# A change to a kernel

A Trainium2 kernel in raw Bass for eight cores. Each change is traced through the code before it is run; then its result is given, and at the end why.

## The inputs

From the reference program:

~~~python
D_MODEL = 1024
BATCH = 16
SEQ = 2048
DEPTH = 1
NSA_HEADS = 8
NSA_KV_HEADS = 2
NSA_GROUP = NSA_HEADS // NSA_KV_HEADS
HEAD_DIM = 64
CMP_BLOCK = 32
CMP_STRIDE = 16
CMP_HIDDEN = 256
SEL_BLOCK = 64
SEL_TOPK = 8
WINDOW = 256
WIN_QBLOCK = 128
FORCE_SCORE = 1.0e4
RET_HEADS = 4
RET_QK_DIM = 64
RET_V_DIM = 128
RET_CHUNK = 128
D_FF = 4 * D_MODEL
ROPE_THETA = 10000.0
EPS = 1e-6
NEG_INF = -1.0e30
NSA_Q_DIM = NSA_HEADS * HEAD_DIM
NSA_KV_DIM = NSA_KV_HEADS * HEAD_DIM
NSA_GATE_DIM = 3 * NSA_HEADS
RET_QK_WIDTH = RET_HEADS * RET_QK_DIM
RET_V_WIDTH = RET_HEADS * RET_V_DIM
MIX_WIDTH = NSA_Q_DIM + RET_V_WIDTH
IN_SIZES = [NSA_Q_DIM, NSA_KV_DIM, NSA_KV_DIM, NSA_KV_DIM, NSA_KV_DIM, NSA_KV_DIM, NSA_KV_DIM,
            NSA_GATE_DIM, RET_QK_WIDTH, RET_QK_WIDTH, RET_V_WIDTH, RET_V_WIDTH]
IN_WIDTH = sum(IN_SIZES)
def setup_inputs(seed: int = 0) -> dict:
    key = jax.random.key(seed)
    ks = jax.random.split(key, 16)
    nrm = lambda k, shape, s: jax.random.normal(k, shape, jnp.float32) * s
    L = DEPTH
    return {
        "x": nrm(ks[0], (BATCH, SEQ, D_MODEL), 1.0),
        "ln1_w": 1.0 + nrm(ks[1], (L, D_MODEL), 0.02),
        "w_in": nrm(ks[2], (L, D_MODEL, IN_WIDTH), D_MODEL ** -0.5),
        "q_norm_w": 1.0 + nrm(ks[3], (L, HEAD_DIM), 0.02),
        "k_norm_w": 1.0 + nrm(ks[4], (L, 3, HEAD_DIM), 0.02),
        "cmp_pe_k": nrm(ks[5], (L, CMP_BLOCK, HEAD_DIM), 0.02),
        "cmp_pe_v": nrm(ks[6], (L, CMP_BLOCK, HEAD_DIM), 0.02),
        "cmp_wk1": nrm(ks[7], (L, CMP_BLOCK * HEAD_DIM, CMP_HIDDEN), (CMP_BLOCK * HEAD_DIM) ** -0.5),
        "cmp_wk2": nrm(ks[8], (L, CMP_HIDDEN, HEAD_DIM), CMP_HIDDEN ** -0.5),
        "cmp_wv1": nrm(ks[9], (L, CMP_BLOCK * HEAD_DIM, CMP_HIDDEN), (CMP_BLOCK * HEAD_DIM) ** -0.5),
        "cmp_wv2": nrm(ks[10], (L, CMP_HIDDEN, HEAD_DIM), CMP_HIDDEN ** -0.5),
        "ret_norm_w": 1.0 + nrm(ks[11], (L, RET_HEADS, RET_V_DIM), 0.02),
        "w_out": nrm(ks[12], (L, MIX_WIDTH, D_MODEL), MIX_WIDTH ** -0.5),
        "ln2_w": 1.0 + nrm(ks[13], (L, D_MODEL), 0.02),
        "w_up": nrm(ks[14], (L, D_MODEL, D_FF), D_MODEL ** -0.5),
        "w_down": nrm(ks[15], (L, D_FF, D_MODEL), D_FF ** -0.5),
    }
~~~

## The kernel

This version passes the check below. Parts that the changes do not touch are left out, as marked.

~~~python
from contextlib import ExitStack
import numpy as np
import concourse.bass as bass
import concourse.mybir as mybir
from concourse.bass_utils import run_bass_kernel_spmd
F32 = mybir.dt.float32
BF16 = mybir.dt.bfloat16
ALU = mybir.AluOpType
AF = mybir.ActivationFunctionType
NEG = -30000.0
S = 2048
D = 1024
CH = 512
# ... lines 14 to 30 left out
    half = 32
    inv = (10000.0 ** (-np.arange(half, dtype=np.float32) / half)).astype(np.float32)
    ang = np.arange(S, dtype=np.float32)[:, None] * inv[None, :]
    cos = np.cos(ang).astype(np.float32).T
    sin = np.sin(ang).astype(np.float32).T
# ... lines 36 to 48 left out
    cs = np.arange(127) * 16
# ... lines 50 to 77 left out
def build(NB=2, NCH=NCH_FULL, consts=None):
    nc = bass.Bass("TRN2", target_bir_lowering=False)
    gamma_c = consts["_gamma_c"]
    NT = NB * NCH
    def din(name, shape):
        return nc.dram_tensor(name, list(shape), F32, kind="ExternalInput").ap()
    x_d = din("x", [NB, S, D])
# ... lines 85 to 98 left out
    cd = {k: din(k, v.shape) for k, v in consts.items() if not k.startswith("_")}
    kept_d = nc.dram_tensor("kept", [26, 128, 4096], BF16, kind="Internal").ap()
    out_d = nc.dram_tensor("out", [NB, S, D], F32, kind="ExternalOutput").ap()
    pe, act, dve, pool, sp = nc.tensor, nc.scalar, nc.vector, nc.gpsimd, nc.sync
    with ExitStack() as es:
        def sb(name, shape, dt=F32):
            return es.enter_context(nc.sbuf_tensor("sb_" + name, list(shape), dt))[:]
# ... lines 106 to 113 stand in the diff
        ovl = sb("ovl", [128, 33], BF16)
        selbias = sb("selbias", [128, 16, 32], F32)
        dmatp = sb("dmatp", [128, 4, 128], F32)
# ... lines 117 to 140 left out
        xh = sb("xh", [128, 4, D], F32)
        tokb = sb("tokb", [128, 4, D], BF16)
        T8 = [sb(f"T8_{i}", [128, 8, CH], BF16) for i in range(2)]
        QT = sb("QT", [96, 8, CH], BF16)
        rqxT = sb("rqxT", [64, 4, CH], BF16)
        rkT = sb("rkT", [64, 4, CH], BF16)
        kz = sb("kz", [128, 4, 64], BF16)
        rv = sb("rv", [128, 4, 512], BF16)
# ... lines 149 to 151 left out
        ss = sb("ss", [128, 8 * NT], F32)
        rstd = sb("rstd", [128, 8 * NT], F32)
        sqb = [sb(f"sqb{i}", [128, CH], BF16) for i in range(2)]
# ... lines 155 to 162 stand in the diff
        HT = sb("HT", [128, 2, 64], BF16)
        score = sb("score", [128, 4, 32], F32)
# ... lines 165 to 167 left out
        mneg = sb("mneg", [128, 4, 96], BF16)
        rd = [sb(f"rd{i}", [128, 4], F32) for i in range(2)]
# ... lines 170 to 176 stand in the diff
        stv = sb("stv", [128, 4], F32)
        actT = [sb(f"actT{i}", [128, 4, CH], BF16) for i in range(2)]
        relu_t = sb("relu_t", [128, CH], F32)
# ... lines 180 to 186 stand in the diff
                 "ws_in0", "ws_in1", "ws_in2", "ws_in3", "kept_in0", "kept_in1", "kept_in2", "kept_in3",
                 "kept_out0", "kept_out1", "kept_out2", "kept_out3"]
        sems = {nm: es.enter_context(nc.semaphore(nm)) for nm in names}
        count = dict.fromkeys(names, 0)
        tok = {}
        def up(name, by=1):
            count[name] += by
# ... lines 194 to 215 stand in the diff
        WCOL = [0] * 4 + [1, 2, 3] + [None] * 4
        def rope_dst(n, i):
            t0 = (n % NCH) * CH
# ... lines 219 to 229 left out
        def attention_order(n):
            ci = n % NCH
            pieces = [("ret", n, s, p) for s in range(4) for p in range(9)][::-1]
            pend = []
            pushed = 0
            for g in range(2):
                for stage in ("c", "w", "s"):
                    kts = {"c": [0], "w": list(range(max(0, 4 * ci - 2), 4 * ci + 4)),
                           "s": list(range(4 * ci + 4))}[stage]
                    for r in range(4):
                        for kt in kts:
                            yield (stage + "_score", n, g, r, kt)
                            pend.append((stage, g, r, kt, kt == kts[0], kt == kts[-1]))
                            pushed += 1
                            final = stage == "s" and r == 3 and kt == kts[-1]
                            flush = final or (stage != "s" and r == 3 and kt == kts[-1])
                            while len(pend) > (0 if flush else 2):
                                stg, g_, r_, kt_, first, last = pend.pop(0)
                                yield (stg + "_pv", n, g_, r_, kt_, first, last)
                                if last:
                                    yield ("branch", n, g_, r_, stg)
                                    if pieces:
                                        yield pieces.pop()
                            if pushed % 3 == 0 and pieces:
                                yield pieces.pop()
                    if stage == "c":
                        yield ("topk", n, g)
                    if stage == "w":
                        yield ("maskT", n, g)
# ... lines 259 to 276 stand in the diff
                        yield ("vc", n)
# ... lines 278 to 283 stand in the diff
                            yield ("wfree", (n, "S2"))
                    if k >= 11:
                        yield ("rv", n, 2 * (k - 11))
                        yield ("rv", n, 2 * (k - 11) + 1)
# ... lines 288 to 293 stand in the diff
                for kv in range(2):
                    if n == 0:
                        yield ("bias", kv)
                    yield ("cmp1", n, kv)
# ... lines 298 to 304 stand in the diff
                    yield ("wout", n, t)
                    if t == 3:
# ... lines 307 to 335 stand in the diff
                kind = st[0]
                if kind == "init":
                    pe.wait_ge(*tok["ident"])
                    pe.wait_ge(*tok["init"])
                elif kind == "consts":
                    pe.wait_ge(*tok["const", 0])
# ... lines 342 to 360 stand in the diff
                        b = k % 3
                        w = wslot((n, KEY[k]), "p (kc n) -> p kc n", kc=8)
                        if k in (0, 4, 5, 7):
                            pe.wait_ge(*tok["w", (n, KEY[k])])
                        if k == 0:
                            for t in range(4):
                                pe.wait_ge(*tok["feat", n, "x", t])
# ... lines 368 to 490 left out
                elif kind in ("c_score", "w_score", "s_score"):
# ... lines 492 to 506 left out
                    elif kind == "w_score":
# ... lines 508 to 516 left out
                        if qb == dg + 2:
                            mm = pe.matmul(bank[b][:, qb * 128:(qb + 1) * 128], ident, trigt, start=False, stop=True,
                                           skip_group_check=True)
                    else:
                        dg = kt - 4 * ci
# ... lines 522 to 526 left out
                        if dg >= 0:
                            mm = pe.matmul(bank[b][:, dg * 128:(dg + 1) * 128], ident, trile, start=False, stop=True,
                                           skip_group_check=True)
# ... lines 530 to 532 left out
                elif kind in ("c_pv", "w_pv", "s_pv"):
                    _, n, g, r, kt, first, last = st
# ... lines 535 to 541 stand in the diff
                    pe.wait_ge(*tok["exp", (n, g, r, kt), kind[0]])
# ... lines 543 to 569 left out
                elif kind == "ret":
                    _, n, s, p = st
                    ts_ = slice(s * 128, (s + 1) * 128)
                    if p == 0:
                        b = ring("A")
                        if s == 0:
                            pe.wait_ge(*tok["roped", n, 10])
                        pe.wait_ge(*evac[b])
                        for hr in range(4):
                            mm = pe.transpose(bankh[b][:, hr * 64:(hr + 1) * 64], rkT[:, hr, ts_], ident[0:64, 0:64])
# ... lines 580 to 591 stand in the diff
                        pe.wait_ge(*tok["state_bf", n, s])
                        pe.wait_ge(*tok["rv_rows", n, s])
# ... lines 594 to 600 stand in the diff
                        mm.then_inc(*up("pe_ret"))
                        tok["y", n, s] = b, at("pe_ret")
                    elif p == 4:
                        b = ring("A")
                        pe.wait_ge(*tok["kz", n, s])
                        pe.wait_ge(*evac[b])
                        for hr in range(4):
                            hs = slice(hr * 128, (hr + 1) * 128)
                            mm = pe.matmul(bank[b][0:64, hs], kz[:, hr, :], rv[:, s, hs], start=hr == 0, stop=hr == 3,
                                           skip_group_check=True)
                        mm.then_inc(*up("pe_ret"))
                        tok["kv_new", n, s] = b, at("pe_ret")
                elif kind == "wout":
# ... lines 614 to 627 stand in the diff
                        tok["wlast", (n, f"O{nh}")] = at("pe_wout")
                elif kind == "up":
                    _, n, fc, fs = st
                    w = wslot((n, "U", fc), "p (kc n) -> p kc n", kc=8)
                    b = ring("A")
                    if fs == 0:
                        pe.wait_ge(*tok["w", (n, "U", fc)])
                    if fc == 0 and fs == 0:
                        for t in range(4):
                            pe.wait_ge(*tok["feat", n, "h", t])
                    pe.wait_ge(*evac[b])
                    for kc in range(8):
                        mm = pe.matmul(bank[b], w[:, kc, fs * 128:(fs + 1) * 128], T8[1][:, kc, :],
                                       start=kc == 0, stop=kc == 7, skip_group_check=True)
                    mm.then_inc(*up("pe_up"))
                    tok["up", n, fc, fs] = b, at("pe_up")
                    tok["wlast", (n, "U", fc)] = at("pe_up")
# ... lines 645 to 651 stand in the diff
                    pe.wait_ge(*evac[b])
                    for fs in range(4):
                        mm = pe.matmul(bank[b], actT[fc % 2][:, fs, t * 128:(t + 1) * 128],
                                       w[:, fs, nh * 512:(nh + 1) * 512], start=fs == 0, stop=fs == 3,
                                       skip_group_check=True)
# ... lines 657 to 660 left out
        def act_program():
            slots = 0
            for st in order():
# ... lines 664 to 669 left out
                elif kind == "ln":
                    _, n, what, t = st
                    col = 8 * n + (4 if what == "h" else 0) + t
                    src = xs if what == "x" and n > 0 else xh[:, t, :]
                    if what == "h":
                        act.wait_ge(*tok["res", n, t])
                    elif n > 0:
# ... lines 677 to 685 stand in the diff
                                   scale=1.0 / D).then_inc(*up("act_ln"))
                    act.wait_ge(*at("act_ln"))
                    act.activation(rstd[:, col:col + 1], rstd[:, col:col + 1], AF.Exp,
                                   scale=-0.5).then_inc(*up("act_ln"))
# ... lines 690 to 702 stand in the diff
                        b, ready = tok["proj", n, k]
                        act.wait_ge(*ready)
                        act.activation(sqb[k % 2], bank[b], AF.Square).then_inc(*up("act_proj"))
# ... lines 706 to 832 left out
        def dve_program():
            chains = 0
            for st in order():
# ... lines 836 to 854 left out
                elif kind == "tail":
                    _, n = st
                    if n % NCH == 0:
# ... lines 858 to 860 left out
                        dve.memset(vcw, 0.0).then_inc(*up("dve_proj"))
                        tok["state_bf", n, 0] = at("dve_proj")
                    else:
# ... lines 864 to 868 left out
                        c.then_inc(*up("dve_proj"))
                    tok["tail", n] = at("dve_proj")
                elif kind == "ln":
                    _, n, what, t = st
# ... lines 873 to 891 stand in the diff
                        b, _ready = tok["proj", n, j]
                        dve.wait_ge(*tok["rs", n, j])
                        dve.scalar_tensor_tensor(qnb[j % 3], bank[b], qkw[:, WCOL[j]:WCOL[j] + 1], rstd_t[j % 2],
                                                 ALU.mult, ALU.mult).then_inc(*up("dve_proj"))
                        evac[b] = tok["qn", n, j] = at("dve_proj")
# ... lines 897 to 911 stand in the diff
                            dve.tensor_tensor(u, u, v, ALU.add).then_inc(*up("dve_proj"))
                            dve.wait_ge(*at("dve_proj"))
                            for dst, r0 in rope_dst(n, i):
# ... lines 915 to 921 left out
                        a.then_inc(*up("dve_proj"))
# ... lines 923 to 987 left out
                elif kind == "topk":
# ... lines 989 to 999 left out
                    dve.tensor_scalar(mneg[:, :, 64:96], sctmp, -NEG, NEG, ALU.mult, ALU.add).then_inc(*up("dve_topk"))
                    tok["mneg", n, g] = at("dve_topk")
                elif kind == "ret":
                    _, n, s, p = st
                    y = ysb[s % 2]
                    if p == 0:
                        b, ready = tok["kzT", n, s]
                        dve.wait_ge(*ready)
                        dve.tensor_tensor(kz, bankh[b][:, 0:256].rearrange("p (h d) -> p h d", h=4),
# ... lines 1009 to 1020 stand in the diff
                        dve.wait_ge(*at("dve_ret"))
                        dve.tensor_tensor(stv, stm, stm, ALU.mult).then_inc(*up("dve_ret"))
                        dve.wait_ge(*at("dve_ret"))
                        dve.scalar_tensor_tensor(stv, st1[:, n, s, 4:8], 1.0 / 128, stv, ALU.mult,
                                                 ALU.subtract).then_inc(*up("dve_ret"))
                        tok["var", n, s] = at("dve_ret")
                    elif p == 4:
                        b, ready = tok["kv_new", n, s]
                        dve.wait_ge(*ready)
# ... lines 1030 to 1033 left out
                        a.then_inc(*up("dve_ret"))
# ... lines 1035 to 1037 left out
                        dve.scalar_tensor_tensor(st2, stm, -1.0, stv, ALU.mult, ALU.mult).then_inc(*up("dve_ret"))
                        tok["yscale", n, s] = at("dve_ret")
                    elif p == 8:
# ... lines 1041 to 1045 left out
                        dve.tensor_tensor(tokb[:, s, 512:1024].rearrange("p (h v) -> p h v", h=4), y,
                                          rgs[:, s, :].rearrange("p (h v) -> p h v", h=4),
                                          ALU.mult).then_inc(*up("dve_ret"))
                        tok["ret_out", n, s] = tok["ysb_read", s % 2] = at("dve_ret")
                elif kind == "wout":
                    _, n, t = st
                    dve.wait_ge(*tok["x", n, t])
                    for nh in range(2):
                        b, ready = tok["wout", n, t, nh]
                        dst = xh[:, t, nh * 512:(nh + 1) * 512]
                        dve.wait_ge(*ready)
                        dve.tensor_tensor(dst, dst, bank[b], ALU.add).then_inc(*up("dve_res"))
                        evac[b] = tok["res", n, t] = tok["added", t, nh] = at("dve_res")
                elif kind == "down":
                    _, n, fc, t, nh = st
                    b, ready = tok["down", n, fc, t, nh]
                    dst = xh[:, t, nh * 512:(nh + 1) * 512]
# ... lines 1063 to 1069 stand in the diff
        def pool_program():
            def load(i):
                key = keys[i]
                slot = WS[i % 4]
# ... lines 1074 to 1076 left out
                if kind == "S1":
                    pool.dma_start(wslot(key, "p (kc n) -> p kc n", kc=8), cols(w_in_d, 512, 768)).then_inc(*up(name, 16))
# ... lines 1079 to 1097 left out
            for st in order():
                kind = st[0]
                if kind == "load":
                    pool.dma_start(ident, cd["c_ident"]).then_inc(*up("ident_in", 16))
                    tok["ident"] = at("ident_in")
                    load(0)
                    for dst, key in ((rt, "c_rt"), (onesb, "c_ones"), (cmpmask, "c_cmpmask"),
                                     (trile, "c_trile"), (trigt, "c_trigt"), (ovl, "c_ovl")):
                        pool.dma_start(dst, cd[key]).then_inc(*up("const_sw", 16))
                    for g in range(2):
                        pool.dma_start(ksT[64:96, g, :], cd["c_E"]).then_inc(*up("const_sw", 16))
                    pool.dma_start(pek, pek_d).then_inc(*up("const_sw", 16))
                    pool.dma_start(pev, pev_d).then_inc(*up("const_sw", 16))
                    pool.dma_start(wg, cols(w_in_d, 1280, 1304)).then_inc(*up("const_sw", 16))
                    pool.dma_start(wk2, wk2_d.rearrange("(mh p) d -> p mh d", p=128)).then_inc(*up("const_sw", 16))
                    pool.dma_start(wv2, wv2_d.rearrange("(mh p) d -> p mh d", p=128)).then_inc(*up("const_sw", 16))
                    tok["const", 0] = at("const_sw")
                    for i in range(1, 4):
# ... lines 1116 to 1143 stand in the diff
                        sp.dma_start(dst, src).then_inc(*up("const_in", 16))
                    tok["const", 1] = at("const_in")
# ... lines 1146 to 1184 stand in the diff
            for program in programs:
                next(program)
# ... lines 1187 to 1214 left out
    for ci in range(cores):
# ... lines 1216 to 1219 left out
def kernel(**inputs):
# ... lines 1221 to 1224 left out
    NB = 2
# ... lines 1226 to 1230 left out
~~~

## The check

Each version is built for the chip and then run in the instruction-level simulator with its race detector on. The run must end, and the outputs must be finite and agree with the reference within bounds. A version can fail by a data race, a semaphore race, a deadlock, NaN or inf, wrong values, a read of memory that it has not written, or a refusal by the build. The simulator fills memory that was never written with NaN and refuses most reads of bytes that still belong to an earlier tile.

## Change 1, to the kernel above

~~~diff
--- before.py
+++ after.py
@@ -106,8 +106,7 @@
         ident = sb("ident", [128, 128], BF16)
         rt = sb("rt", [128, 128], BF16)
         onesb = sb("onesb", [128, 128], BF16)
-        cos = sb("cos", [128, S], F32)
-        sin = sb("sin", [128, S], F32)
+        cs = sb("cs", [128, 2, CH], F32)
         cmpmask = sb("cmpmask", [128, S], BF16)
         trile = sb("trile", [128, 128], BF16)
         trigt = sb("trigt", [128, 128], BF16)
@@ -155,8 +154,10 @@
         rstd_t = [sb(f"rstd_t{i}", [128, CH], F32) for i in range(2)]
         qnb = [sb(f"qnb{i}", [128, CH], BF16) for i in range(3)]
         xs = sb("xs", [128, D], F32)
-        t1 = [xs[:, i * CH:(i + 1) * CH] for i in range(2)]
-        ysb = [xs[:, i * 512:(i + 1) * 512].rearrange("p (h v) -> p h v", h=4) for i in range(2)]
+        tokx = sb("tokx", [128, 2, D], BF16)
+        t1y = sb("t1y", [128, 2 * CH], F32)
+        t1 = [t1y[:, i * CH:(i + 1) * CH] for i in range(2)]
+        ysb = [t1y[:, i * 512:(i + 1) * 512].rearrange("p (h v) -> p h v", h=4) for i in range(2)]
         t2 = [sb(f"t2_{i}", [128, CH], F32) for i in range(2)]
         ysq = sb("ysq", [128, 4, 128], BF16)
         PT = [sb(f"PT{i}", [128, CH], BF16) for i in range(4)]
@@ -170,7 +171,7 @@
         rdi = [sb(f"rdi{i}", [128, 4], F32) for i in range(2)]
         ff = [sb(f"ff{i}", [128, 4], F32) for i in range(2)]
         otmp = sb("otmp", [128, 4, 64], F32)
-        innb = [sb(f"innb{i}", [128, 128], BF16) for i in range(4)]
+        innb = sb("innb", [128, 4, 128], BF16)
         st1 = sb("st1", [128, NT, 4, 8], F32)
         st2 = sb("st2", [128, 4], F32)
         stm = sb("stm", [128, 4], F32)
@@ -180,7 +181,7 @@
         WS = [sb(f"WS{i}", [128, 4096], BF16) for i in range(4)]
         bank = [es.enter_context(nc.psum_tensor(f"pb{i}", [128, 512], F32))[:] for i in range(8)]
         bankh = [b.bitcast(BF16) for b in bank]
-        names = ["const_in", "const_sw", "dve_init", "ident_in", "lnw1_in", "x_in0", "x_in1", "x_in2", "x_in3", "xs_in", "x_out",
+        names = ["const_in", "const_sw", "dve_init", "ident_in", "lnw1_in", "x_in0", "x_in1", "x_in2", "x_in3", "xs_in", "x_out0", "x_out1", "x_out2", "x_out3", "cs_in",
                  "pe_ln", "pe_proj", "pe_cmp", "pe_score", "pe_pv", "pe_ret", "pe_wout", "pe_up", "pe_down",
                  "act_ln", "act_proj", "act_cmp", "act_exp", "act_mask", "act_ret", "act_mix", "act_up",
                  "dve_ln", "dve_proj", "dve_cmp", "dve_branch", "dve_topk", "dve_ret", "dve_res",
@@ -194,22 +195,29 @@
             return sems[name], by
         def at(name):
             return sems[name], count[name]
+        def ffn_keys(n):
+            return [(n, "U", 0)] + [k for fc in range(8) for k in ([(n, "U", fc + 1)] if fc < 7 else []) + [(n, "D", fc)]]
         keys = []
         for n in range(NT):
-            keys += [(n, k) for k in ("S0", "S1", "S2", "S3", "S4", "S5", "CK", "CV", "O0", "O1")]
-            for fc in range(8):
-                keys += [(n, "U", fc), (n, "D", fc)]
+            keys += [(n, k) for k in ("S0", "S1", "S2", "S3", "S4", "S5", "CK", "CV")]
+            keys += ffn_keys(n - 1) if n > 0 else []
+            keys += [(n, "O0"), (n, "O1")]
+        keys += ffn_keys(NT - 1)
         item = {k: i for i, k in enumerate(keys)}
-        PER = 26
+        place = {}
+        for k in keys:
+            place.setdefault(k[1:], len(place))
+        fresh = [keys.index((0,) + k[1:]) == i for i, k in enumerate(keys)]
         def width(i):
             return 2048 if keys[i][1] == "S1" else 4096
         def wslot(key, pattern, **kw):
             return WS[item[key] % 4][:, 0:width(item[key])].rearrange(pattern, **kw)
         evac = [None] * 8
-        turn = {"A": 0, "B": 0}
+        BANKS = {"A": (0, 1, 2, 3), "acc": (4, 5), "down": (6, 7), "wout": (4, 5, 6, 7)}
+        turn = dict.fromkeys(BANKS, 0)
         def ring(which):
             turn[which] += 1
-            return (turn[which] - 1) % 5 if which == "A" else 5 + (turn[which] - 1) % 3
+            return BANKS[which][(turn[which] - 1) % len(BANKS[which])]
         NTASK = 11
         KEY = ["S0"] * 4 + ["S1"] + ["S2"] * 2 + ["S3"] * 4
         COL = [0, 128, 256, 384, 0, 0, 256, 0, 128, 256, 384]
@@ -259,18 +267,65 @@
             yield ("mix", n)
             while pieces:
                 yield pieces.pop()
+        def dense_order(n):
+            for fc in range(8):
+                if n > 0:
+                    if fc == 0:
+                        for fs in range(4):
+                            yield ("up", n - 1, 0, fs), 2
+                        yield ("wfree", (n - 1, "U", 0)), 0
+                    if fc < 7:
+                        for fs in range(4):
+                            yield ("up", n - 1, fc + 1, fs), 2
+                        yield ("wfree", (n - 1, "U", fc + 1)), 0
+                if n + 1 < NT:
+                    if 2 <= fc <= 5:
+                        yield ("T", n + 1, "x", fc - 2), 1
+                    if 1 <= fc <= 4:
+                        yield ("ln", n + 1, "x", fc - 1), 1
+                    if fc <= 3:
+                        yield ("xs", n + 1, fc), 0
+                if n > 0:
+                    for t in range(4):
+                        for nh in range(2):
+                            yield ("down", n - 1, fc, t, nh), 1
+                        if fc == 7:
+                            yield ("store", n - 1, t), 0
+                    yield ("wfree", (n - 1, "D", fc)), 0
+        def weight(st, ci):
+            if st[0] in ("c_score", "s_score"):
+                return 4.5 - (max(0, st[4] - 4 * ci) if st[0] == "s_score" else 0)
+            if st[0] == "w_score":
+                dg = st[4] - 4 * ci
+                return min(3, dg + 2) - max(0, dg) + 1.5
+            return {"ret": 2, "topk": 8, "maskT": 6}.get(st[0], 0)
+        def merged(n):
+            attention = list(attention_order(n))
+            dense = list(dense_order(n))
+            all_a = sum(weight(st, n % NCH) for st in attention)
+            all_d = sum(w for _, w in dense)
+            done_a = done_d = 0
+            at_ = 0
+            for st in attention:
+                yield st
+                done_a += weight(st, n % NCH)
+                while at_ < len(dense) and done_d * all_a * 0.95 <= done_a * all_d:
+                    yield dense[at_][0]
+                    done_d += dense[at_][1]
+                    at_ += 1
+            for st, _ in dense[at_:]:
+                yield st
         def order():
             yield ("load",)
             yield ("init",)
+            for t in range(5):
+                if t > 0:
+                    yield ("T", 0, "x", t - 1)
+                if t < 4:
+                    yield ("ln", 0, "x", t)
+            yield ("consts",)
             for n in range(NT):
-                yield ("xload", n)
                 yield ("tail", n)
-                if n == 0:
-                    for t in range(4):
-                        yield ("ln", 0, "x", t)
-                    for t in range(4):
-                        yield ("T", 0, "x", t)
-                    yield ("consts",)
                 for k in range(NTASK + 2):
                     yield ("proj", n, k)
                     if k == 4:
@@ -278,6 +333,8 @@
                     if k in (3, 4, 10):
                         yield ("wfree", (n, KEY[k]))
                     yield ("rope_norm", n, k - 1)
+                    if n > 0 and 3 <= k < 7:
+                        yield ("T", n - 1, "h", k - 3)
                     if 7 <= k < 11:
                         yield ("kvg", n, k - 7)
                         if k == 10:
@@ -288,6 +345,7 @@
                         if k == 12:
                             yield ("wfree", (n, "S4"))
                     yield ("rope", n, k - 2)
+                yield ("cosload", n + 1)
                 for t in range(4):
                     yield ("rg", n, t)
                 yield ("wfree", (n, "S5"))
@@ -298,7 +356,7 @@
                     yield ("wfree", (n, "CK" if kv == 0 else "CV"))
                     yield ("cmp2", n, kv)
                 yield ("cmp3", n)
-                yield from attention_order(n)
+                yield from merged(n)
                 for t in range(4):
                     yield ("T", n, "m", t)
                 for t in range(4):
@@ -307,29 +365,10 @@
                         yield ("wfree", (n, "O0"))
                         yield ("wfree", (n, "O1"))
                     yield ("ln", n, "h", t)
-                    if t >= 1:
-                        yield ("T", n, "h", t - 1)
-                yield ("T", n, "h", 3)
-                for fs in range(4):
-                    yield ("up", n, 0, fs)
-                yield ("wfree", (n, "U", 0))
-                for fc in range(8):
-                    if fc < 7:
-                        for fs in range(4):
-                            yield ("up", n, fc + 1, fs)
-                        yield ("wfree", (n, "U", fc + 1))
-                    if n + 1 < NT:
-                        if 2 <= fc <= 5:
-                            yield ("T", n + 1, "x", fc - 2)
-                        if 1 <= fc <= 4:
-                            yield ("ln", n + 1, "x", fc - 1)
-                        if fc <= 3:
-                            yield ("xs", n + 1, fc)
-                    for t in range(4):
-                        for nh in range(2):
-                            yield ("down", n, fc, t, nh)
-                    yield ("wfree", (n, "D", fc))
-                yield ("store", n)
+            for t in range(4):
+                yield ("T", NT - 1, "h", t)
+            for st, _ in dense_order(NT):
+                yield st
             yield ("end",)
         def pe_program():
             for st in order():
@@ -342,19 +381,17 @@
                     pe.wait_ge(*tok["const", 1])
                 elif kind == "T":
                     _, n, what, t = st
-                    for half in range(2):
-                        b = ring("A")
-                        pe.wait_ge(*tok["rows", n, what, t])
-                        if what == "m":
-                            pe.wait_ge(*tok["ret_out", n, t])
-                        pe.wait_ge(*evac[b])
-                        for j in range(4):
-                            kc = half * 4 + j
-                            mm = pe.transpose(bankh[b][:, j * 128:(j + 1) * 128],
-                                              tokb[:, t, kc * 128:(kc + 1) * 128], ident)
-                        mm.then_inc(*up("pe_ln"))
-                        tok["T", n, what, t, half] = b, at("pe_ln")
-                        tok["rows_read", t] = at("pe_ln")
+                    rows = tokx[:, t % 2, :] if what == "x" else tokb[:, t, :]
+                    b = 7 if what == "h" else ring("A")
+                    pe.wait_ge(*tok["rows", n, what, t])
+                    if what == "m":
+                        pe.wait_ge(*tok["ret_out", n, t])
+                    pe.wait_ge(*evac[b])
+                    for kc in range(8):
+                        mm = pe.transpose(bankh[b][:, kc * 128:(kc + 1) * 128], rows[:, kc * 128:(kc + 1) * 128], ident)
+                    mm.then_inc(*up("pe_ln"))
+                    tok["T", n, what, t] = b, at("pe_ln")
+                    tok["rows_read", t % 2 if what == "x" else 2 + t] = at("pe_ln")
                 elif kind == "proj":
                     _, n, k = st
                     if k < NTASK:
@@ -535,7 +572,7 @@
                     slot, lo, hi = tok["PT", (n, g, r, kt), kind[0]]
                     pt = PT[slot]
                     if first:
-                        tok["acc", n, g, r] = ring("B")
+                        tok["acc", n, g, r] = ring("acc")
                     b = tok["acc", n, g, r]
                     o3 = bank[b][:, 0:260].rearrange("p (q e) -> p q e", q=4)
                     v = {"c_pv": vcmp_aug[:, g, 0:65], "w_pv": vw_aug[:, kt, g, 0:65], "s_pv": vs_aug[:, kt, g, 0:65]}
@@ -580,12 +617,13 @@
                         mm.then_inc(*up("pe_ret"))
                         tok["kzT", n, s] = b, at("pe_ret")
                     elif p == 1:
+                        b = ring("A")
+                        pe.wait_ge(*evac[b])
                         for hr in range(4):
-                            b = ring("A")
-                            pe.wait_ge(*evac[b])
-                            pe.matmul(bank[b][:, 0:128], rkT[:, hr, ts_], rqxT[:, hr, ts_], start=True, stop=True,
-                                      skip_group_check=True).then_inc(*up("pe_ret"))
-                            tok["inner", n, s, hr] = b, at("pe_ret")
+                            mm = pe.matmul(bank[b][:, hr * 128:(hr + 1) * 128], rkT[:, hr, ts_], rqxT[:, hr, ts_],
+                                           start=hr == 0, stop=hr == 3, skip_group_check=True)
+                        mm.then_inc(*up("pe_ret"))
+                        tok["inner", n, s] = b, at("pe_ret")
                     elif p == 2:
                         b = ring("A")
                         pe.wait_ge(*tok["innb", n, s])
@@ -594,7 +632,7 @@
                         pe.wait_ge(*evac[b])
                         for hr in range(4):
                             hs = slice(hr * 128, (hr + 1) * 128)
-                            pe.matmul(bank[b][:, hs], innb[hr], rv[:, s, hs], start=hr == 0, stop=False,
+                            pe.matmul(bank[b][:, hs], innb[:, hr, :], rv[:, s, hs], start=hr == 0, stop=False,
                                       skip_group_check=True)
                             mm = pe.matmul(bank[b][:, hs], rqxT[:, hr, ts_], state_bf[:, hr, :], start=False,
                                            stop=hr == 3, skip_group_check=True)
@@ -614,14 +652,14 @@
                     _, n, t = st
                     for nh in range(2):
                         w = wslot((n, f"O{nh}"), "p (kc n) -> p kc n", kc=8)
-                        b = ring("B")
+                        b = ring("wout")
                         if t == 0:
                             pe.wait_ge(*tok["w", (n, f"O{nh}")])
                         if nh == 0:
                             pe.wait_ge(*tok["feat", n, "m", t])
                         pe.wait_ge(*evac[b])
                         for kc in range(8):
-                            mm = pe.matmul(bank[b], T8[0][:, kc, t * 128:(t + 1) * 128], w[:, kc, :],
+                            mm = pe.matmul(bank[b], T8[1][:, kc, t * 128:(t + 1) * 128], w[:, kc, :],
                                            start=kc == 0, stop=kc == 7, skip_group_check=True)
                         mm.then_inc(*up("pe_wout"))
                         tok["wout", n, t, nh] = b, at("pe_wout")
@@ -645,7 +683,7 @@
                 elif kind == "down":
                     _, n, fc, t, nh = st
                     w = wslot((n, "D", fc), "p (fs n) -> p fs n", fs=4)
-                    b = ring("B")
+                    b = ring("down")
                     if t == 0 and nh == 0:
                         pe.wait_ge(*tok["w", (n, "D", fc)])
                         pe.wait_ge(*tok["actT", n, fc])
@@ -677,9 +715,10 @@
                         act.wait_ge(*tok["xs", n, t])
                     else:
                         act.wait_ge(*tok["x", n, t])
-                    if ("rows_read", t) in tok:
-                        act.wait_ge(*tok["rows_read", t])
-                    act.activation(tokb[:, t, :], src, AF.Square,
+                    slot = t % 2 if what == "x" else 2 + t
+                    if ("rows_read", slot) in tok:
+                        act.wait_ge(*tok["rows_read", slot])
+                    act.activation(tokx[:, t % 2, :] if what == "x" else tokb[:, t, :], src, AF.Square,
                                    accum_out=ss[:, col:col + 1]).then_inc(*up("act_ln"))
                     act.wait_ge(*at("act_ln"))
                     act.activation(rstd[:, col:col + 1], ss[:, col:col + 1], AF.Ln, bias=epsb,
@@ -690,13 +729,11 @@
                     tok["rs1", n, what, t] = at("act_ln")
                 elif kind == "T" and st[2] == "m":
                     _, n, what, t = st
-                    for half in range(2):
-                        b, ready = tok["T", n, what, t, half]
-                        act.wait_ge(*ready)
-                        act.activation(T8[0][:, half * 4:(half + 1) * 4, t * 128:(t + 1) * 128],
-                                       bankh[b][:, 0:512].rearrange("p (j q) -> p j q", j=4),
-                                       AF.Copy).then_inc(*up("act_mix"))
-                        evac[b] = tok["feat", n, what, t] = at("act_mix")
+                    b, ready = tok["T", n, what, t]
+                    act.wait_ge(*ready)
+                    act.activation(T8[1][:, :, t * 128:(t + 1) * 128], bankh[b].rearrange("p (j q) -> p j q", j=8),
+                                   AF.Copy).then_inc(*up("act_mix"))
+                    evac[b] = tok["feat", n, what, t] = at("act_mix")
                 elif kind == "proj":
                     _, n, k = st
                     if k < NTASK and WCOL[k] is not None:
@@ -873,19 +910,16 @@
                     col = 8 * n + (4 if what == "h" else 0) + t
                     src = xs if what == "x" and n > 0 else xh[:, t, :]
                     dve.wait_ge(*tok["rs1", n, what, t])
-                    dve.tensor_scalar(tokb[:, t, :], src, rstd[:, col:col + 1], None, ALU.mult).then_inc(*up("dve_ln"))
+                    dve.tensor_scalar(tokx[:, t % 2, :] if what == "x" else tokb[:, t, :], src, rstd[:, col:col + 1], None, ALU.mult).then_inc(*up("dve_ln"))
                     tok["rows", n, what, t] = at("dve_ln")
                 elif kind == "T" and st[2] != "m":
                     _, n, what, t = st
                     lnw, dst = (lnw1, T8[0]) if what == "x" else (lnw2, T8[1])
-                    for half in range(2):
-                        b, ready = tok["T", n, what, t, half]
-                        dve.wait_ge(*ready)
-                        dve.tensor_tensor(dst[:, half * 4:(half + 1) * 4, t * 128:(t + 1) * 128],
-                                          bankh[b][:, 0:512].rearrange("p (j q) -> p j q", j=4),
-                                          lnw[:, half * 4:(half + 1) * 4].unsqueeze(2).broadcast_to([128, 4, 128]),
-                                          ALU.mult).then_inc(*up("dve_ln"))
-                        evac[b] = tok["feat", n, what, t] = at("dve_ln")
+                    b, ready = tok["T", n, what, t]
+                    dve.wait_ge(*ready)
+                    dve.tensor_tensor(dst[:, :, t * 128:(t + 1) * 128], bankh[b].rearrange("p (j q) -> p j q", j=8),
+                                      lnw.unsqueeze(2).broadcast_to([128, 8, 128]), ALU.mult).then_inc(*up("dve_ln"))
+                    evac[b] = tok["feat", n, what, t] = at("dve_ln")
                 elif kind == "rope_norm":
                     _, n, j = st
                     if 0 <= j < NTASK and WCOL[j] is not None:
@@ -897,15 +931,16 @@
                 elif kind == "rope":
                     _, n, i = st
                     if 0 <= i < NTASK:
-                        t0 = (n % NCH) * CH
                         b, ready = tok["rot", n, i]
                         u, v = t1[i % 2], t2[i % 2]
                         if i >= 2:
                             dve.wait_ge(*tok["roped", n, i - 2])
                         dve.wait_ge(*tok["qn", n, i])
-                        dve.tensor_tensor(u, qnb[i % 3], cos[:, t0:t0 + CH], ALU.mult)
+                        if i == 0:
+                            dve.wait_ge(*tok["cs", n])
+                        dve.tensor_tensor(u, qnb[i % 3], cs[:, 0, :], ALU.mult)
                         dve.wait_ge(*ready)
-                        dve.tensor_tensor(v, bank[b], sin[:, t0:t0 + CH], ALU.mult).then_inc(*up("dve_proj"))
+                        dve.tensor_tensor(v, bank[b], cs[:, 1, :], ALU.mult).then_inc(*up("dve_proj"))
                         evac[b] = at("dve_proj")
                         dve.wait_ge(*at("dve_proj"))
                         if i in (7, 8):
@@ -1009,12 +1044,11 @@
                                           zeta8.unsqueeze(2).broadcast_to([128, 4, 64]), ALU.mult).then_inc(*up("dve_ret"))
                         evac[b] = tok["kz", n, s] = at("dve_ret")
                     elif p == 1:
-                        for hr in range(4):
-                            b, ready = tok["inner", n, s, hr]
-                            dve.wait_ge(*ready)
-                            dve.tensor_tensor(innb[hr], bank[b][:, 0:128], dmatp[:, hr, :],
-                                              ALU.mult).then_inc(*up("dve_ret"))
-                            evac[b] = tok["innb", n, s] = at("dve_ret")
+                        b, ready = tok["inner", n, s]
+                        dve.wait_ge(*ready)
+                        dve.tensor_tensor(innb, bank[b].rearrange("p (h q) -> p h q", h=4), dmatp,
+                                          ALU.mult).then_inc(*up("dve_ret"))
+                        evac[b] = tok["innb", n, s] = at("dve_ret")
                     elif p == 3:
                         dve.wait_ge(*tok["stats", n, s])
                         dve.tensor_scalar(stm, st1[:, n, s, 0:4], 1.0 / 128, None, ALU.mult).then_inc(*up("dve_ret"))
@@ -1063,7 +1097,7 @@
                     dve.wait_ge(*ready)
                     dve.wait_ge(*tok["added", t, nh])
                     dve.tensor_tensor(dst, dst, bank[b], ALU.add).then_inc(*up("dve_res"))
-                    evac[b] = tok["added", t, nh] = tok["done", n] = at("dve_res")
+                    evac[b] = tok["added", t, nh] = tok["done", n, t] = at("dve_res")
                 yield
         def cols(w, a, b):
             return w[:, a:b].rearrange("(kc p) n -> p kc n", p=128)
@@ -1116,28 +1150,36 @@
                         load(i)
                 elif kind == "wfree":
                     i = item[st[1]] + 4
-                    if i < PER:
+                    if i < len(keys) and fresh[i]:
                         pool.wait_ge(*tok["wlast", st[1]])
-                        pool.wait_ge(*tok["kept", i - 4])
+                        if fresh[i - 4]:
+                            pool.wait_ge(*tok["kept", i - 4])
                         load(i)
                 yield
         def sp_program():
-            def xload(n):
-                for t in range(4):
-                    r0 = (n % NCH) * CH + t * 128
-                    sp.dma_start(xh[:, t, :], x_d[n // NCH, r0:r0 + 128, :]).then_inc(*up(f"x_in{t}", 16))
-                    tok["x", n, t] = at(f"x_in{t}")
-            def keep(j):
-                sp.wait_ge(*tok["w", keys[j]])
-                sp.dma_start(kept_d[j, :, 0:width(j)], WS[j % 4][:, 0:width(j)]).then_inc(*up(f"kept_out{j % 4}", 16))
-                tok["kept", j] = at(f"kept_out{j % 4}")
+            def xload(n, t):
+                r0 = (n % NCH) * CH + t * 128
+                sp.dma_start(xh[:, t, :], x_d[n // NCH, r0:r0 + 128, :]).then_inc(*up(f"x_in{t}", 16))
+                tok["x", n, t] = at(f"x_in{t}")
+            def cosload(n):
+                t0 = (n % NCH) * CH
+                sp.dma_start(cs[:, 0, :], cd["c_cos"][:, t0:t0 + CH]).then_inc(*up("cs_in", 16))
+                sp.dma_start(cs[:, 1, :], cd["c_sin"][:, t0:t0 + CH]).then_inc(*up("cs_in", 16))
+                tok["cs", n] = at("cs_in")
+            def keep(i):
+                sp.wait_ge(*tok["w", keys[i]])
+                sp.dma_start(kept_d[place[keys[i][1:]], :, 0:width(i)],
+                             WS[i % 4][:, 0:width(i)]).then_inc(*up(f"kept_out{i % 4}", 16))
+                tok["kept", i] = at(f"kept_out{i % 4}")
             for st in order():
                 kind = st[0]
                 if kind == "load":
                     sp.dma_start(lnw1, lnw1_d).then_inc(*up("lnw1_in", 16))
                     tok["lnw1"] = at("lnw1_in")
-                    xload(0)
-                    for dst, src in ((cos, cd["c_cos"]), (sin, cd["c_sin"]), (selbias, cd["c_selbias"]),
+                    for t in range(4):
+                        xload(0, t)
+                    cosload(0)
+                    for dst, src in ((selbias, cd["c_selbias"]),
                                      (dmatp, cd["c_dmatp"]), (zeta8, cd["c_zeta8"]), (xit, cd["c_xi"]),
                                      (lnw2, lnw2_d), (qkw, qkw_d),
                                      (retw, retw_d.broadcast_to([128, 512]))):
@@ -1146,39 +1188,46 @@
                 elif kind == "consts":
                     for j in range(2):
                         keep(j)
-                elif kind == "xload":
+                elif kind == "cosload":
                     _, n = st
-                    if n > 0:
-                        sp.wait_ge(*tok["stored", n - 1])
-                        xload(n)
+                    if n < NT:
+                        sp.wait_ge(*tok["roped", n - 1, NTASK - 1])
+                        cosload(n)
                 elif kind == "xs":
                     _, n, t = st
                     r0 = (n % NCH) * CH + t * 128
-                    sp.wait_ge(*(tok["rows", n, "x", t - 1] if t else tok["ret_out", n - 1, 3]))
+                    if t > 0:
+                        sp.wait_ge(*tok["rows", n, "x", t - 1])
+                    elif n > 1:
+                        sp.wait_ge(*tok["rows", n - 1, "x", 3])
                     sp.dma_start(xs, x_d[n // NCH, r0:r0 + 128, :]).then_inc(*up("xs_in", 16))
                     tok["xs", n, t] = at("xs_in")
                 elif kind == "wfree":
-                    j = item[st[1]] + 2
-                    if j < PER:
-                        keep(j)
-                    i = item[st[1]] + 4
-                    j = i % PER
-                    if PER <= i < len(keys):
+                    i = item[st[1]] + 2
+                    if i < len(keys) and fresh[i]:
+                        keep(i)
+                    i += 2
+                    if i < len(keys) and not fresh[i]:
                         sp.wait_ge(*tok["wlast", st[1]])
-                        sp.wait_ge(*tok["kept", j])
-                        if i - 4 < PER:
+                        sp.wait_ge(*tok["kept", keys.index((0,) + keys[i][1:])])
+                        if fresh[i - 4]:
                             sp.wait_ge(*tok["kept", i - 4])
-                        sp.dma_start(WS[i % 4][:, 0:width(i)], kept_d[j, :, 0:width(i)]).then_inc(*up(f"kept_in{i % 4}", 16))
+                        sp.dma_start(WS[i % 4][:, 0:width(i)], kept_d[place[keys[i][1:]], :, 0:width(i)]
+                                     ).then_inc(*up(f"kept_in{i % 4}", 16))
                         tok["w", keys[i]] = at(f"kept_in{i % 4}")
                 elif kind == "store":
-                    _, n = st
-                    t0 = (n % NCH) * CH
-                    sp.wait_ge(*tok["done", n])
-                    sp.dma_start(out_d[n // NCH, t0:t0 + CH, :].rearrange("(t p) d -> p t d", p=128), xh
-                                 ).then_inc(*up("x_out", 16))
-                    tok["stored", n] = at("x_out")
+                    _, n, t = st
+                    r0 = (n % NCH) * CH + t * 128
+                    sp.wait_ge(*tok["done", n, t])
+                    sp.dma_start(out_d[n // NCH, r0:r0 + 128, :], xh[:, t, :]).then_inc(*up(f"x_out{t}", 16))
+                    tok["stored", n, t] = at(f"x_out{t}")
+                    if n + 1 < NT:
+                        for q in ([t - 1] if t > 0 else []) + ([3] if t == 3 else []):
+                            sp.wait_ge(*tok["stored", n, q])
+                            xload(n + 1, q)
                 elif kind == "end":
-                    sp.wait_ge(*at("x_out"))
+                    for t in range(4):
+                        sp.wait_ge(*at(f"x_out{t}"))
                 yield
         programs = [pe_program(), act_program(), dve_program(), pool_program(), sp_program()]
         for _ in order():
~~~

### Trace

1. Hunks in order.
- `cos`, `sin` [128,2048] become `cs` [128,2,512].
- `tokx` and `t1y` are new; `t1`, `ysb` move from `xs` to `t1y`. `innb` becomes one tile.
- Semaphores: `x_out` splits in four, `cs_in` is new.
- `keys`, `place`, `fresh` replace `PER`; rings become A=0..3, acc=4,5, down=6,7, wout=4..7.
- `dense_order`, `weight`, `merged` spread the previous chunk's FFN over attention; T "h" moves into the next projection; `cosload` is new.
- PE: eight transposes per bank, bank 7 for "h"; one bank for `inner`; wout reads T8[1].
- ACT and DVE: matching reads. Pool and SP: weight reloads, per-tile store and xload.

2. Space. Removed: 2 × 8192 B. Added: `cs` 4096, `tokx` 4096, `t1y` 4096. The net is 4096 B less per partition, so space is not in question.

3. `cs`. Is the half-sequence window loaded before use and kept until last use? `cosload(0)` issues two DMAs, so `tok["cs",0]` is 32; DVE waits for it at i == 0. `cosload(n+1)` comes after k = 12, whose `rope` is i = 10, and SP waits `tok["roped", n, 10]`. Both products of i = 10 precede that token. For n = 1 the target is 64, and no increment towards it starts before 32 was waited on. At n = 7, `("cosload", 8)` is skipped by `if n < NT`. The `np.arange` named `cs` stands above `def build`.

4. `xs`, `t1y`. The old wait on `ret_out` protected `ysb` inside `xs`. Now `xs` has only x rows: (1,0) goes into an unused buffer, (1,1) waits `rows 1,x,0`, (2,0) waits `rows 1,x,3`. That row write follows ACT's `rs1`, so both readers are done. In `t1y`, chunk n+1's rope follows DVE's `ret_out`, which passed through PE T "m", ACT, PE wout and back to DVE by `dve.wait_ge(*ready)`.

5. `tokx`, `tokb`. Slots 0,1 are x and 2..5 are tokb rows. `ln 0,x,2` waits `rows_read 0`, set by T 0,x,0 one turn earlier. `ln 1,x,0` waits T 0,x,2. `ln n,h,t` waits T n,m,t through key 2+t. Can chunk n+1's attention overwrite tokb before T n,h reads it? T n,h,t stands at k = 3..6 and DVE itself waits `tok["T"...]` there, before any ret write; ACT's attention work follows scores issued after it on PE.

6. T8. T8[0] is rewritten for n+1 inside `merged(n)`; projection, rv and rg of n stand earlier, and wout now uses T8[1]. T8[1] cycles: ACT writes m(n), wout(n) reads; DVE writes h(n) after transposes that follow every wout; up(n) reads in `merged(n+1)`; the trailing `for st, _ in dense[at_:]` drains before T n+1,m. The Trainium skill (TensorE) states that MATMULs start and complete in program order, so the transpose's increment covers the earlier up reads.

7. The eight-transpose bank. 8 × 128 bf16 is 2048 B, exactly one bank. The PSUM page says 2-byte transposes clear the bits and overwrite, in aligned pairs here; nothing accumulates. DVE reads one PSUM operand and `lnw` [128,8] broadcast, which is legal. `inner`: start only at hr = 0, then disjoint columns; the cleared bits make each later head overwrite. One DVE product reads it after `tok["inner", n, s]`.

8. Banks. acc alternates 4,5; each branch is yielded directly after its last pv, before the bank returns two accumulators later. Down alternates 6,7 and each is evacuated in its own step. Eight wout uses per chunk end on bank 7, so T h,0 waits the final wout add; T h,1 waits `evac[7]`. Is bank 7 free during k = 3..6? `proj` uses `k % 3`; the rotation bank is chosen in lines left out, so this stays unverified.

9. Ring A of four with `up` interleaved. A bank must get its new `evac` before four more ring takes. kzT, inner, kv_new and T x are evacuated in their own step. The y bank of p == 2 is read by ACT in omitted lines. With three scores and one up between pieces, an evacuation as late as p == 3 could be too late; DVE's p == 3 wait on `stats` is consistent with ACT reading at p == 2 or 3. Nothing printed decides it. Zero weight for pv and branch means no dense item lands between them, since the loop condition had already failed.

10. Weight slots. Items: n = 0 gives 0..7 S0..CV, 8,9 O0,O1; n = 1 gives 10..17, then 18..33 FFN of chunk 0, 34,35 O. FFN keys run U0,U1,D0,U2,D1,...,U7,D6,D7, and `dense_order` frees them in that order. Fresh are 0..9 and 18..33; `place` counts 26, matching `kept_d`.
- wfree 14 (S4 of 1): pool loads 18; item 14 is not fresh, so `wlast` suffices, since PE waited its DMA.
- wfree 16: SP keeps 18, whose `w` was set at wfree 14. wfree 18: pool loads 22 and waits `kept 18`, already recorded.
- wfree 6: SP loads 10, waiting `kept 0` and `kept 6` (set at wfree 4). wfree 8 loads 12 with `kept 8` set at wfree 6.
- wfree 30 reloads 34 from place 8. The last trips fall out by `i < len(keys)`.
If S3 frees before S2, kept 3 and kept 2 come from wfree 1 and 0, both earlier.

11. `xh`. `store n,t` waits `done n,t`; q goes none, 0, 1, then 2 and 3, each after `stored`. wout n+1 waits `tok["x", n+1, t]`, recorded in `merged(n+1)`. The down adds of n run before the store, on top of wout's `added`. ACT's ln-h read of `xh` precedes `rs1`, rows, T h, up and so every down add.

12. Hang or missing token? Every wait takes a token recorded earlier in one shared order, and each queue follows that order; the printed waits therefore form no cycle. `xs` t stands at fc = t after `ln` t-1; `ln` t is at fc = t+1 and T at t+2. `dense_order(NT)` omits next-chunk items. A remaining `ring("B")` in omitted lines would fail, but none is printed.

13. Weighing. No printed line yields a fault. The riskiest new access is ACT writing T8[1] for "m" over up's operands; it is closed by `act.wait_ge(*ready)` on a transpose issued after all ups. The doubt left is the y bank in the shorter ring and the rotation bank beside bank 7, either of which would be a data race. The forecast is a pass.

Verdict before the run: it passes the check (chance of passing: 80 in 100).

### Result

The version passed the check. It also gave the right result on a Trainium2 chip.

## Why change 1 passed

A near version failed with a data race:

~~~text
RaceCondition: Single-core race (core 0)
WRITE(sb_tokx) without proper synchronization with prior op READ(sb_tokx) which is PE instruction #1, but this WRITE is only synchronized with PE instructions through #0.
Prior Instruction I-123 :  PE Matmult out=[dt.bfloat16@pb0_set:[[1024, 128], [1, 128]]] in=[dt.bfloat16@sb_ident_set:[[128, 128], [1, 128]], dt.bfloat16@sb_tokx_set:[[2048, 128], [1, 128]]] start_tensor_calc=True stop_tensor_calc=True is_transpose=True tile_size=(128, 128) tile_position=(0, 0) 
[cut]
~~~

From that version to this one (the hunks that bear on the fault; 3 others are left out):

~~~diff
--- before.py
+++ after.py
@@ -319,8 +319,9 @@
             yield ("load",)
             yield ("init",)
-            for t in range(4):
-                yield ("ln", 0, "x", t)
-            for t in range(4):
-                yield ("T", 0, "x", t)
+            for t in range(5):
+                if t > 0:
+                    yield ("T", 0, "x", t - 1)
+                if t < 4:
+                    yield ("ln", 0, "x", t)
             yield ("consts",)
             for n in range(NT):
~~~

`tokx` has two row slots, `tokx[:, t % 2, :]`, where the old code gave each `t` its own `tokb` row. So `ln 0,x,2` reuses the slot of t = 0, and its write must wait until PE has transposed row 0. The guard is conditional: `if ("rows_read", slot) in tok:` emits a wait only when the transpose stands earlier in `order()`.

In the near version all four `ln` steps came before any `T`. At t = 2 the key was absent, no wait was emitted, and the overwrite of the slot was unordered with the transpose. Its message shows this: a WRITE of `sb_tokx` against a PE transpose (`is_transpose=True`) reading `sb_tokx` into `pb0`, PE instruction #1, while the write is ordered only through #0. The message, as far as it is printed, names neither the writer nor the slot; likely it is the `AF.Square` write of `ln 0,x,2` on slot 0.

Here the `for t in range(5)` loop yields `("T", 0, "x", t - 1)` before `("ln", 0, "x", t)`. T 0 is traced before `ln 2`, T 1 before `ln 3`, so the key exists and `act.wait_ge(*tok["rows_read", slot])` is emitted. The DVE rewrite follows through `rs1`. Later chunks keep the order: T 0 at fc = 2, `ln 2` at fc = 3. The rule comes from the code and the message.

The trace in hindsight. The forecast was right. Step 5 decided it: `ln 0,x,2` waits on the key that T 0,x,0 set one turn earlier. One detail is false: step 3 calls the `cs` window a half-sequence one, while `CH` = 512 of `S` = 2048 is a quarter; the argument of that step does not rest on it. Step 13 ranks the T8[1] write as the riskiest access, while the near version broke at `tokx`, which step 5 had closed with a correct reason, though it did not mention that the wait vanishes when the key is absent. Step 9 on the y bank and step 8 on the rotation bank rested on left-out lines; the simulator pass shows no race there, and the chip run gave the right result. Part of step 5, on ACT's attention work, also leaned on unseen lines.

To carry over. When a buffer shrinks to fewer slots and its reuse wait is emitted only if a token already exists, check in the trace order that the reader's step comes before the step that rewrites its slot, the first round included.
